# Differential attention block with gated convolution branch and output projection

A Trainium2 kernel in raw Bass, and a series of changes to it. Each change is traced through the code, then its result is given.

The kernel normalises and transposes 16 row tiles of `x` into `ht`, split into high and low float32r halves, and each projection is summed from three matmuls per contraction slice over such halves. TensorE then runs 28 projection tiles in blocks of 512 columns, in the order of `SEQ`; ScalarE writes the high half of a block into a `stage` buffer, VectorE the low half, and SyncE stores it to DRAM. Attention runs in rounds chosen by `by_plan`, with 64 gate units of 24 matmuls interleaved, and a merge and an output projection follow. All five engines have their own instruction streams, and only explicit semaphore counts order them: `proj_done`, `hi_done`, `dve_done` and `stored` for the projections, `first_in`, `unit_w`, `unit_done` and `gate_out` for the gates.

## The inputs

The reference program's inputs, by name, type and shape:

~~~text
x: float32 [1, 2048, 1024]
positions: int32 [1, 2048]
pre_norm_w: float32 [1, 1024]
w_in: float32 [1, 1024, 6144]
merge_bias: float32 [1, 2, 1024]
lambda_q1: float32 [1, 64]
lambda_k1: float32 [1, 64]
lambda_q2: float32 [1, 64]
lambda_k2: float32 [1, 64]
subln_w: float32 [1, 128]
w_att_out: float32 [1, 512, 1024]
conv_w: float32 [1, 3, 1, 512]
w_conv_out: float32 [1, 512, 1024]
w_out: float32 [1, 1024, 1024]
post_norm_w: float32 [1, 1024]
~~~

## The kernel

This version passes the check below. Parts that the changes do not touch are left out, as marked.

~~~python
from contextlib import ExitStack
import numpy as np
import concourse.bass as bass
import concourse.mybir as mybir
from concourse.alu_op_type import AluOpType as ALU
ACT = mybir.ActivationFunctionType
F32 = mybir.dt.float32
F32R = mybir.dt.float32r
I32 = mybir.dt.int32
AX_X = mybir.AxisListType.X
P = 128
D = 1024
S = 2048
KT = D // P
CHUNK_SHIFT = 6
VH = 4
SH = 2 * VH
HD = 64
VD = 128
WIDTH = 512
ROPE = HD // 4
HALF = ROPE // 2
REST = HD - ROPE
THETA = 500000.0
EPS = 1e-6
SUB_EPS = 1e-5
LAMBDA_INIT = 0.8 - 0.6
SCALE = HD ** -0.5
MASKED = -1e30
LOWEST = -3e38
BLK = 512
NB = S // BLK
NT = S // P
QPB = BLK // P
QK_TILES = 8
Z_TILES = 4
CONV_TILES = 16
GATE_TILES = 16
N_TILES = QK_TILES + Z_TILES + CONV_TILES + GATE_TILES
# ... lines 40 to 42 left out
LINE = QK_TILES + Z_TILES + CONV_TILES
CONV_P = Z_TILES
QK_P = CONV_P + CONV_TILES
PIECES = GATE_TILES + KT
QK_ORDER = (0, 4, 1, 5, 2, 6, 3, 7)
SEQ = [(p, b) for p in range(LINE - 2) for b in range(NB)] + [
    (p, b) for b in (1, 2, 3, 0) for p in (LINE - 2, LINE - 1)]
AT = {pb: i for i, pb in enumerate(SEQ)}
FIRST_PAIR_P = QK_P + 4
SLOTS = 14
TURN = (6.28125, 0.00193500518798828125, 3.01991693e-07)
ROUND = 1.5 * 2 ** 23
PI_BELOW = 3.1415925
TILES = VH * NT
PAIRS = TILES // 2
QB = 2 * P
UNITS = GATE_TILES * NB
PER_UNIT = 3 * KT
LEAD = 2 * PER_UNIT
K_IN, V_IN, Q_IN = 2 * 16, 2 * 16, 4 * 16
RING = 5
WO_AT = ((), (), (0,), (1,), (2,), (3,), (4, 5), (6, 7))
USES = 2 * KT + 2 * QPB
def tile_of(p):
    return p + Z0 if p < QK_P else QK_ORDER[p - QK_P]
def kind_of(p):
    return "z" if p < CONV_P else "conv" if p < QK_P else "qk"
def place_of(p):
    return p if p < CONV_P else (p - CONV_P) % 4 if p < QK_P else tile_of(p) % 4
# ... lines 72 to 77 left out
def segments(j):
# ... lines 79 to 83 left out
    return out
def stores_before(p):
    return NT // 4 + sum(stores_of(x) for x in range(p))
def stage_at(p, b):
    return (2, 3, 0, 1)[(AT[p, b] - AT[LINE - 2, 1]) % 4] if p >= LINE - 2 else b
def stored_before(p, b):
    return NT // 4 + sum(stores_of(x) for x, y in SEQ[:AT[p, b]] if stage_at(x, y) == stage_at(p, b))
def stored_in_all(i):
    return NT // 4 + sum(stores_of(x) for x, y in SEQ if stage_at(x, y) == i)
def done_at(p, b):
    return NT + AT[p, b] + 1
def x_place(i):
    return (i % 4, i // 4 + 1) if i < 8 else (i % 2, 3 + (i - 8) // 2)
def x_user_before(i):
    return None if i < 4 else i - 4 if i < 10 else i - 2
class Plan:
# ... lines 100 to 119 left out
    def tile(self, G):
        pair, i = divmod(G, NT)
        return pair, (NT - 1 - i if pair % 2 else i)
    def keys(self, G):
        return P * (self.tile(G)[1] + 1) if self.causal else S
    def chunks(self, G):
        n = self.keys(G)
        return [(c, min(BLK, n - c)) for c in range(0, n, BLK)]
    def masked(self, G, c):
        return not self.causal or c == self.chunks(G)[-1][0]
    def before(self, G):
        return sum(len(self.chunks(x)) for x in range(G))
    def masks_before(self, G):
        return sum(self.masked(x, c) for x in range(G) for c, _ in self.chunks(x))
    def slot(self, G, c):
        return c // BLK if G < TILES // 2 else NB - 1 - c // BLK
    def next_keys(self, G, c):
        return S - BLK - c if G // NT == 1 else c
    def uses(self, G, c):
        return c < self.keys(G)
    def first_use(self, G, c):
        return self.uses(G, c) and (G % NT == 0 or not self.uses(G - 1, c))
    def last_use(self, G, c):
        return self.uses(G, c) and (G % NT == NT - 1 or not self.uses(G + 1, c))
# ... lines 144 to 173 left out
def units_in(part):
    return range(part[0] // PER_UNIT, part[1] // PER_UNIT)
def build(nc, t):
    with ExitStack() as whole:
        def sem(name):
            return whole.enter_context(nc.semaphore(name))
        def held(name, shape, dt=F32, ctx=whole):
            return ctx.enter_context(nc.sbuf_tensor(name, shape, dt))
        def scratch(name, shape):
            return nc.dram_tensor(name, shape, F32, kind="Internal").ap()
        bank = [whole.enter_context(nc.psum_tensor(f"bank{i}", [P, 512], F32)) for i in range(8)]
# ... lines 185 to 286 left out
        def late_wa(m):
            wa[m] = held(f"wa{m}", [P, 2, KT, P], F32R, late)
        def late_br(k):
            br[k] = held(f"br{k}", [P, 2, BLK], F32R, late)
        def late_wo_hi(k):
            wo_hi[k] = held(f"wo_hi{k}", [P, D], F32R, late)
        def late_wo_lo(k):
            sub = ExitStack()
            wo_raw[k] = held(f"wo_raw{k}", [P, D], F32, sub)
            sub.close()
            wo_lo[k] = held(f"wo_lo{k}", [P, D], F32R, late)
        def late_ring(i):
            ring[i] = held(f"ring{i}", [P, BLK], F32, late)
# ... lines 300 to 364 left out
        pv_done, sq_done, ss_done, ln_done, r_done = (
            sem("pv_done"), sem("sq_done"), sem("ss_done"), sem("ln_done"), sem("r_done"))
        o_normed, o_gated, o_hi_done, o_lo_done = (
            sem("o_normed"), sem("o_gated"), sem("o_hi_done"), sem("o_lo_done"))
        att_stored = [sem(f"att_stored{i}") for i in range(2)]
        unit_w = [sem(f"unit_w{i}") for i in range(2)]
        first_in = [sem(f"first_in{i}") for i in range(2)]
        ht_in = [sem(f"ht_in{i}") for i in range(KT // 2)]
        ht_free, unit_done, gate_out = sem("ht_free"), sem("unit_done"), sem("gate_out")
        gate_stored = [sem(f"gate_stored{i}") for i in range(2)]
        wa_in = [sem(f"wa_in{i}") for i in range(4)]
        wo_in = [sem(f"wo_in{i}") for i in range(KT // 2)]
        wo_hi_done, wo_lo_done = sem("wo_hi_done"), sem("wo_lo_done")
        br_in = [sem(f"br_in{half}") for half in range(2)]
        post_in = sem("post_in")
        ring_loaded = [sem(f"ring_loaded{i}") for i in range(RING)]
        gate_ready = sem("gate_ready")
        y_done, y_gated, m_sum, m_hi_done, m_lo_done = (
# ... lines 383 to 388 left out
        def by_plan(eng, attend):
            eng.wait_ge(flag_ready, 1)
            causal = eng.value_load(causal_flag[0:1, 0:1], min_val=0, max_val=1)
            with eng.If(causal == 1):
                attend(Plan(True))
            with eng.Else():
                attend(Plan(False))
        def columns(i):
            return i // QPB, slice(i % QPB * P, (i % QPB + 1) * P)
        def h_slot(bb, k):
            i = (KT * bb + k) % SLOTS
            return ht[0][:, i] if i < KT else hx[i - KT][:]
        def unit_weights(u):
            return first_w[u] if u < 2 else w[u % 2]
        def pieces_at(p):
            q = 2 * (p - CONV_P)
            return (q, q + 1) if 0 <= q < PIECES else (None, None)
        def wa_group(m):
            return 0 if m < 3 else 1 if m == 3 else m // 2
        def ring_at(n, i):
            return (n * USES + i) % RING
        def ring_count(n, i):
            return (n * USES + i) // RING + 1
        def rows_before(n, i):
            return sum(x % USES >= 2 * KT for x in range((n * USES + i) % RING, n * USES + i, RING))
        @block.sync
        def _(sp):
            def load_x(i):
                before = x_user_before(i)
                if before is not None:
                    sp.wait_ge(x_normed, before + 1)
                sp.dma_start(x_in[x_place(i)[0]][:], t["x"][i * P:(i + 1) * P, :]).then_inc(x_loaded[x_place(i)[0]], 16)
# ... lines 421 to 436 left out
            sp.dma_start(rope_cols[:], t["rope_cols"]).then_inc(cols_in, 16)
            sp.dma_start(bias[:], t["bias"]).then_inc(cols_in, 16)
            sp.dma_start(conv_w[:], t["conv_w"]).then_inc(cols_in, 16)
            sp.dma_start(sub_w[:, 0:1], t["subln_w"]).then_inc(small_in, 16)
            sp.dma_start(qc[:].bitcast(I32), t["positions_by_tile"]).then_inc(small_in, 16)
            for i in range(NT):
# ... lines 443 to 445 left out
                sp.dma_start(v_s[:, i * P:(i + 1) * P, :].rearrange("s p e -> p s e"),
                             stage[i % 4][:]).then_inc(stored[i % 4], 16)
            sp.wait_ge(v_done, NT)
            sp.dma_start(cos_z[:].bitcast(I32), t["positions"].to_broadcast([P, S])).then_inc(pos_in, 16)
# ... lines 450 to 468 left out
            def store_piece(q):
                sp.wait_ge(piece_lo_done, q + 1)
                sp.dma_start(split_s[q], piece[q % 2][:].bitcast(F32)).then_inc(piece_stored[q % 2], 16)
            def before_tile(p):
                if p + 2 < LINE:
                    load_tile(p + 2)
                if p == 2:
                    sp.wait_ge(table_sin, 2)
                    sp.dma_start(rope_s[0], cos_z[:]).then_inc(table_stored, 16)
                    sp.dma_start(rope_s[1], sin_z[:]).then_inc(table_stored, 16)
                    sp.wait_ge(chunk_step, 4)
                    sp.dma_start(chunk_s, kc_z[0:1, :]).then_inc(table_stored, 16)
                if p == CONV_P - 1:
                    load_piece(0)
                if p == QK_P:
                    for s_ in piece_stored:
                        sp.wait_ge(s_, 16 * PIECES // 2)
                    sp.dma_start(cos_t[:], rope_s[0]).then_inc(table_in, 16)
                    sp.dma_start(sin_t[:], rope_s[1]).then_inc(table_in, 16)
            def store_block(p, b):
# ... lines 489 to 494 left out
                if kind == "z":
                    sp.dma_start(z_s[p * P:(p + 1) * P, cs], stage[st][:, 0, :]).then_inc(stored[st], 16)
                elif kind == "conv":
                    c0 = (p - CONV_P) // 4 * P
                    sp.dma_start(cv_s[:, c0:c0 + P, cs].rearrange("s p e -> p s e"), stage[st][:]
                                 ).then_inc(stored[st], 16)
                elif j:
                    for lo, hi, row in segments(j):
                        sp.dma_start(qk_s[tile_of(p) // 4, :, row:row + hi - lo, cs].rearrange("s p e -> p s e"),
                                     stage[st][lo:hi]).then_inc(stored[st], 16)
                else:
                    for half in range(2):
                        rows = qk_s[tile_of(p) // 4, half, :, cs].rearrange("(h r) n -> h r n", r=HD)
                        for a in range(2):
                            sp.dma_start(rows[:, a * HALF:(a + 1) * HALF, :], stage[st][a * HD:(a + 1) * HD, half, :]
                                         ).then_inc(stored[st], 16)
            for p in range(LINE - 2):
                qa, qb = pieces_at(p)
# ... lines 513 to 534 left out
            def load_q(plan, B):
                pair, ti = plan.tile(2 * B)
# ... lines 537 to 540 left out
                                     qk_s[0, half, pair * P:(pair + 1) * P, qs].rearrange("(h j) n -> j h n", h=2)
                                     ).then_inc(q_loaded[B % 2], 16)
            def load_unit(u):
                if u >= 4:
                    sp.wait_ge(unit_done, u - 1)
                sp.dma_start(unit_weights(u)[:].bitcast(F32),
                             split_s[u % GATE_TILES].rearrange("p s (k c) -> p s k c", k=KT)
                             ).then_inc(first_in[u] if u < 2 else unit_w[u % 2], 16)
            for p in (LINE - 2, LINE - 1):
                before_tile(p)
            for i, (p, b) in enumerate(SEQ[-2 * NB:]):
                store_block(p, b)
                if i == 1:
                    sp.wait_ge(proj_done, AT[LINE - 1, 1] + 1)
                    for s_ in stored:
                        sp.wait_ge(s_, 16 * stores_before(FIRST_PAIR_P))
                    sp.wait_ge(ht_stored, 16 * (NB - 1))
                    sp.wait_ge(table_stored, 48)
# ... lines 559 to 578 left out
            def store_gate(u):
                g, bb = u % GATE_TILES, u // GATE_TILES
                sp.wait_ge(gate_out, u + 1)
                sp.dma_start(gate_s[g * P:(g + 1) * P, bb * BLK:(bb + 1) * BLK], gate_st[u % 2][:]
                             ).then_inc(gate_stored[u % 2], 16)
            def load_h(bb, k):
                sp.dma_start(h_slot(bb, k).bitcast(F32), ht_s[bb - 1][:, k]).then_inc(ht_in[k // 2], 16)
            def store_att(plan, B):
                pair, ti = plan.tile(2 * B)
                sp.wait_ge(o_lo_done, B + 1)
                sp.dma_start(att_s[:, pair * VD:(pair + 1) * VD, ti // 2 * QB:ti // 2 * QB + QB]
                             .rearrange("s p e -> p s e"), o_st[B % 2][:]).then_inc(att_stored[B % 2], 16)
# ... lines 591 to 596 left out
            def load_wa(m):
                sp.dma_start(wa[m][:].bitcast(F32), split_s[GATE_TILES + m].rearrange("p s (k c) -> p s k c", k=KT)
                             ).then_inc(wa_in[wa_group(m)], 16)
            def ring_load(n, i):
# ... lines 601 to 614 left out
                else:
                    r0 = b * BLK + (i - 2 * KT) // 2 * P
                    src = t["x"][r0:r0 + P, (i % 2) * 512:(i % 2) * 512 + 512]
                sp.dma_start(ring[place][:], src).then_inc(ring_loaded[place], 16)
            def gates(part):
                for x in range(part[0], part[1]):
                    u, i = divmod(x, PER_UNIT)
                    bb, g = divmod(u, GATE_TILES)
                    if g == GATE_TILES - 1 and i == 5 and bb < NB - 1:
                        sp.wait_ge(ht_free, bb + 1)
                        for k in (6, 7):
                            load_h(bb + 1, k)
                    if i == PER_UNIT - 1:
                        if 4 <= u + 2 < UNITS:
                            load_unit(u + 2)
                        if u >= 1:
                            store_gate(u - 1)
                        if g % 2 == 1 and g < 12 and bb < NB - 1:
                            load_h(bb + 1, g // 2)
                        if u == 3 * GATE_TILES + 1:
                            for m in range(3):
                                load_wa(m)
            def attend(plan):
                gates((0, LEAD))
                for R in plan.rounds:
                    G = R + 1
# ... lines 641 to 646 left out
                    if R % 2 == 0 and 2 <= R <= TILES:
                        B = R // 2 - 1
                        if B >= 2:
                            sp.wait_ge(o_gated, B - 1)
                        pr, ti = plan.tile(2 * B)
                        sp.dma_start(z_in[B % 2][:], z_s[pr * VD:(pr + 1) * VD, ti // 2 * QB:ti // 2 * QB + QB]
                                     ).then_inc(z_loaded[B % 2], 16)
                    if R % 2 == 1 and 3 <= R <= TILES + 1:
                        B = (R - 3) // 2
# ... lines 656 to 689 left out
            def store_rows(n, o):
                sp.wait_ge(f_out, n * 8 + (o + 1))
                r0 = (NB - 1 - n) * BLK + o // 2 * P
                place = ring_at(n, 2 * KT + o)
                sp.dma_start(t["out"][r0:r0 + P, (o % 2) * 512:(o % 2) * 512 + 512],
                             ring[place][:]).then_inc(y_stored[place], 16)
            store_gate(UNITS - 1)
            sp.wait_ge(pv_done, PAIRS)
# ... lines 698 to 700 left out
            def load_wo(k):
                sp.dma_start(wo_raw[k][:], t["w_out"][k * P:(k + 1) * P, :]).then_inc(wo_in[k // 2], 16)
            load_wa(4)
            for s_ in att_stored:
# ... lines 705 to 741 left out
        def _(pool):
# ... lines 743 to 751 left out
            def attend(plan):
# ... lines 753 to 755 left out
                for G in range(TILES):
                    for i, (c, wide) in enumerate(plan.chunks(G)):
# ... lines 758 to 761 left out
                        nc.gpsimd.tensor_scalar(mask[m % 2][:, 0:wide], kc[:, c:c + wide],
                                                qc[:, plan.tile(G)[1]:plan.tile(G)[1] + 1],
# ... lines 764 to 768 left out
        def _(pe):
            def split_product(out, left, right, start=True, stop=True):
                nc.tensor.matmul(out, left[0], right[0], start=start, stop=False)
                nc.tensor.matmul(out, left[0], right[1], start=False, stop=False)
                return nc.tensor.matmul(out, left[1], right[0], start=False, stop=stop)
            def turn_x(i):
                pe.wait_ge(x_normed, i + 1)
                if i >= 2:
                    pe.wait_ge(ht_lo_done, 2 * (i - 1))
                for g in range(2):
                    for k in range(4):
                        mm = nc.tensor.transpose(bank[2 * (i % 2) + g][:, k * P:(k + 1) * P],
                                                 x_n[i % 2][:, (4 * g + k) * P:(4 * g + k + 1) * P], ident[:])
                    mm.then_inc(x_turned, 1)
            pe.wait_ge(consts_ready, 4)
            turn_x(0)
            turn_x(1)
            for i in range(NT):
                if i + 2 < NT:
                    turn_x(i + 2)
                pe.wait_ge(ht_lo_done, 2 * (i + 1))
                if i >= 4:
                    pe.wait_ge(dve_done, i - 3)
                b, cs = columns(i)
                for k in range(KT):
                    if i == 0 and k % 2 == 0:
                        pe.wait_ge(w_lo_done, k // 2 + 1)
                        pe.wait_ge(w_hi_done, k // 2 + 1)
                    mm = split_product(bank[4 + i % 4][:], (ht[b][:, k, 0, cs], ht[b][:, k, 1, cs]),
                                       (wv_hi[:, k, :], wv_lo[:, k, :]), k == 0, k == KT - 1)
                mm.then_inc(v_done, 1)
            for p, b in SEQ:
# ... lines 801 to 808 left out
            def attend(plan):
                def score(G, c, wide, h):
                    ti = plan.tile(G)[1]
# ... lines 812 to 834 left out
                def values(G, c, wide):
                    B = G // 2
# ... lines 837 to 855 left out
                def square_sums(B):
# ... lines 857 to 861 left out
                    for i in range(2):
                        q0 = QB + plan.tile(2 * B + i)[1] % 2 * P
# ... lines 864 to 866 left out
                def gates(part):
                    for x in range(part[0], part[1]):
                        u, i = divmod(x, PER_UNIT)
                        k, term = divmod(i, 3)
                        bb, g = divmod(u, GATE_TILES)
                        if i == 0:
                            if u < 2:
                                pe.wait_ge(first_in[u], 16)
                            else:
                                pe.wait_ge(unit_w[u % 2], 16 * (u // 2))
                            if u >= 2:
                                pe.wait_ge(gate_out, u - 1)
                        if bb and g == 0 and term == 0 and k % 2 == 0:
                            pe.wait_ge(ht_in[k // 2], 32 * bb)
                        mm = nc.tensor.matmul(bank[2 + u % 2][:], unit_weights(u)[:, term // 2, k, :],
                                              h_slot(bb, k)[:, term % 2, :], start=i == 0, stop=i == PER_UNIT - 1)
                        if i == PER_UNIT - 1:
                            mm.then_inc(unit_done, 1)
                        elif g == GATE_TILES - 1 and i == 5 and bb < NB - 1:
                            mm.then_inc(ht_free, 1)
                pe.wait_ge(dve_done, done_at(LINE - 2, 3))
# ... lines 888 to 942 left out
        def _(act):
            def norm_root(i):
                place, count = x_place(i)
                act.wait_ge(x_loaded[place], 16 * count)
                if i >= 2:
                    act.wait_ge(x_turned, 2 * (i - 1))
                nc.scalar.activation(x_n[i % 2][:], x_in[place][:], ACT.Square,
                                     accum_out=sums[:, 0, i:i + 1]).then_inc(x_squared, 1)
                act.wait_ge(x_squared, i + 1)
                nc.scalar.activation(sums[:, 1, i:i + 1], sums[:, 0, i:i + 1], ACT.Sqrt, bias=eps[:],
                                     scale=1.0 / D).then_inc(x_rooted, 1)
            def ht_split(i):
                b, cs = columns(i)
                for g in range(2):
                    act.wait_ge(x_turned, 2 * i + g + 1)
                    nc.scalar.activation(ht[b][:, 4 * g:4 * g + 4, 0, cs],
                                         bank[2 * (i % 2) + g][:].rearrange("p (k n) -> p k n", k=4), ACT.Copy
                                         ).then_inc(ht_hi_done, 1)
            def split_wv(r):
                act.wait_ge(wv_loaded[r], 16)
                nc.scalar.activation(wv_hi[:, 2 * r:2 * r + 2, :], wv_raw[r][:].rearrange("p (k c) -> p k c", k=2),
                                     ACT.Copy).then_inc(w_hi_done, 1)
            nc.scalar.preload_act_table_set("sqrt_and_others")
            act.wait_ge(consts_ready, 4)
# ... lines 967 to 975 left out
            norm_root(3)
            def tile_w(p):
                if p >= 2:
                    act.wait_ge(proj_done, (p - 1) * NB)
                act.wait_ge(raw_loaded[p % 2], 16 * (p // 2 + 1))
                nc.scalar.activation(w[p % 2][:, 0], raw[p % 2][:].rearrange("p (k c) -> p k c", k=KT), ACT.Copy
                                     ).then_inc(w_hi_done, 1)
            for i in range(NT):
                if i + 2 < NT:
                    ht_split(i + 2)
                if i + 4 < NT:
                    norm_root(i + 4)
                if i == NT - 2:
                    act.wait_ge(x_turned, 2 * NT)
                    tile_w(0)
                act.wait_ge(v_done, i + 1)
                if i >= 4:
                    act.wait_ge(stored[i % 4], 16 * (i // 4))
                nc.scalar.activation(stage[i % 4][:, 0, :].bitcast(F32R), bank[4 + i % 4][:], ACT.Copy
                                     ).then_inc(v_hi_out, 1)
            def split_piece(q):
                act.wait_ge(piece_loaded, 32 * (q + 1))
                if q >= 2:
                    act.wait_ge(piece_stored[q % 2], 16 * (q // 2))
                else:
                    act.wait_ge(table_stored, 48)
                nc.scalar.activation(piece[q % 2][:, 0], piece_raw[:], ACT.Copy).then_inc(piece_hi_done, 1)
            def before_tile(p):
                if p + 1 < LINE:
                    tile_w(p + 1)
                if p == 0:
                    act.wait_ge(cols_in, 48)
                    act.wait_ge(table_step, 14)
                    nc.scalar.activation(cos_z[:], cos_z[:], ACT.Sin).then_inc(table_sin, 1)
                    nc.scalar.activation(sin_z[:], sin_z[:], ACT.Sin, scale=rope_cols[:, 1:2]).then_inc(table_sin, 1)
            def put_out(p, b):
                kind, j = kind_of(p), place_of(p)
                bk = bank[4 * (p % 2) + b]
                st = stage_at(p, b)
                if kind == "conv" and j < 3:
                    return
                if not (kind == "qk" and j == 0):
                    act.wait_ge(proj_done, AT[p, b] + 1)
                if kind != "conv":
                    act.wait_ge(stored[st], 16 * stored_before(p, b))
                if kind == "z":
                    nc.scalar.activation(stage[st][:, 0, :], bk[:], ACT.Sigmoid).then_inc(sig_done, 1)
                elif kind == "conv":
                    if b >= 2:
                        act.wait_ge(dve_done, done_at(p, b - 2))
                    elif p > CONV_P + 3:
                        act.wait_ge(dve_done, done_at(p - 4, b + 2))
                    nth = (p - CONV_P) // 4 * NB + (b + 1)
                    nc.scalar.activation(tmp[b % 2][:], bk[:], ACT.Sigmoid).then_inc(sig_done, 1)
                    act.wait_ge(cv_done, nth)
                    nc.scalar.activation(stage[st][:, 0, :].bitcast(F32R), tmp[b % 2][:], ACT.Copy
                                         ).then_inc(hi_done, 1)
                elif j == 0:
                    act.wait_ge(rot_sum, (p - QK_P) * NB + (b + 1))
                    nc.scalar.activation(stage[st][:, 0, :].bitcast(F32R), tmp[0][:], ACT.Copy
                                         ).then_inc(hi_done, 1)
                else:
                    nc.scalar.activation(stage[st][:, 0, :].bitcast(F32R), bk[:], ACT.Copy
                                         ).then_inc(hi_done, 1)
            for p in range(LINE - 2):
                qa, qb = pieces_at(p)
                before_tile(p)
                if qa is not None:
                    split_piece(qa)
                for b in range(NB):
                    put_out(p, b)
                if qb is not None:
                    split_piece(qb)
            before_tile(LINE - 2)
            for p, b in SEQ[-2 * NB:]:
                put_out(p, b)
            nc.scalar.preload_act_table_set("natural_log_exp_and_others")
            act.wait_ge(lam_step, 2)
            nc.scalar.activation(lam[:, 4:6], lam[:, 2:4], ACT.Exp).then_inc(lam_step, 1)
            def attend(plan):
                def exps(G):
                    act.wait_ge(nb_ready, G + 1)
                    for h, e in enumerate((e1[G % 2], e2[G % 2])):
                        e = e[:, 0:plan.keys(G)]
                        nc.scalar.activation(e, e, ACT.Exp, bias=nbias[G % 2][:, h:h + 1], scale=SCALE,
                                             accum_out=esum[G % 2][:, h:h + 1]).then_inc(exp_done, 1)
                def at_split(G, c, wide):
# ... lines 1063 to 1065 left out
                    q0 = plan.tile(G)[1] % 2 * P
# ... lines 1067 to 1070 left out
                def square_o(B):
                    act.wait_ge(pv_done, B + 1)
                    if B:
                        act.wait_ge(ss_done, B)
                    nc.scalar.activation(o_sq[:], bank[7][:, 0:QB], ACT.Square).then_inc(sq_done, 1)
# ... lines 1076 to 1082 left out
                def o_split(B):
                    act.wait_ge(o_gated, B + 1)
                    if B >= 2:
                        act.wait_ge(att_stored[B % 2], 16 * (B // 2))
                    nc.scalar.activation(o_st[B % 2][:, 0, :].bitcast(F32R), o_n[:], ACT.Copy).then_inc(o_hi_done, 1)
                def gates(part):
                    for u in units_in(part):
                        act.wait_ge(unit_done, u + 1)
                        if u >= 2:
                            act.wait_ge(gate_stored[u % 2], 16 * (u // 2))
                        nc.scalar.activation(gate_st[u % 2][:], bank[2 + u % 2][:], ACT.Copy).then_inc(gate_out, 1)
                gates((0, LEAD))
                for R in plan.rounds:
# ... lines 1096 to 1102 left out
                            at_split(R - 1, *turned_part)
                        if R % 2 == 1 and 3 <= R <= TILES + 1 and j == min(2, len(steps) - 1):
                            inv_root((R - 3) // 2)
                        gates(part)
                    if 0 <= R + 1 < TILES:
                        exps(R + 1)
            by_plan(act, attend)
            def merge(n):
                def sigmoids(m):
                    for half in range(2):
                        o = 2 * m + half
                        act.wait_ge(ring_loaded[ring_at(n, o)], 16 * ring_count(n, o))
                        r = ring[ring_at(n, o)][:]
                        nc.scalar.activation(r, r, ACT.Sigmoid, bias=bias[:, half * KT + m:half * KT + m + 1]
                                             ).then_inc(gate_ready, 1)
                sigmoids(0)
                for m in range(KT):
                    if m + 1 < KT:
                        sigmoids(m + 1)
                    if n and m == 0:
                        act.wait_ge(f_done, n * 8)
                    act.wait_ge(m_sum, n * KT + (m + 1))
                    nc.scalar.activation(m_hi[:, m, :], ring[ring_at(n, 2 * m)][:], ACT.Copy).then_inc(m_hi_done, 1)
                    for k in WO_AT[m] if n == 0 else ():
                        act.wait_ge(wo_in[k // 2], 32)
                        nc.scalar.activation(wo_hi[k][:], wo_raw[k][:], ACT.Copy).then_inc(wo_hi_done, 1)
                for i in range(QPB):
                    for half in range(2):
                        o = 2 * i + half
                        act.wait_ge(f_done, n * 8 + (o + 1))
                        if n or o:
                            act.wait_ge(f_sq, n * 8 + o)
                        nc.scalar.activation(squares[:], bank[4 + o % 4][:], ACT.Square,
                                             accum_out=y_ss[i % 2][:, half:half + 1]).then_inc(f_sq, 1)
                    act.wait_ge(f_sum, n * QPB + (i + 1))
                    nc.scalar.activation(y_ss[i % 2][:, 3:4], y_ss[i % 2][:, 2:3], ACT.Sqrt, bias=eps[:],
                                         scale=1.0 / D).then_inc(f_root, 1)
# ... lines 1140 to 1142 left out
        def _(dve):
            def norm(i):
                dve.wait_ge(x_rooted, i + 1)
                nc.vector.reciprocal(sums[:, 2, i:i + 1], sums[:, 1, i:i + 1]).then_inc(x_recip, 1)
                dve.wait_ge(x_recip, i + 1)
                if i >= 2:
                    dve.wait_ge(x_turned, 2 * (i - 1))
                nc.vector.scalar_tensor_tensor(out=x_n[i % 2][:], in0=x_in[x_place(i)[0]][:], scalar=sums[:, 2, i:i + 1],
                                               in1=norm_w[:], op0=ALU.mult, op1=ALU.mult).then_inc(x_normed, 1)
            def ht_split(i):
                b, cs = columns(i)
                for g in range(2):
                    dve.wait_ge(ht_hi_done, 2 * i + g + 1)
                    nc.vector.tensor_tensor(ht[b][:, 4 * g:4 * g + 4, 1, cs],
                                            bank[2 * (i % 2) + g][:].rearrange("p (k n) -> p k n", k=4),
                                            ht[b][:, 4 * g:4 * g + 4, 0, cs].bitcast(F32), ALU.subtract
                                            ).then_inc(ht_lo_done, 1)
            dve.wait_ge(norm_in, 16)
            dve.wait_ge(consts_ready, 4)
            def split_wv(r):
                dve.wait_ge(w_hi_done, r + 1)
                nc.vector.tensor_tensor(wv_lo[:, 2 * r:2 * r + 2, :], wv_raw[r][:].rearrange("p (k c) -> p k c", k=2),
                                        wv_hi[:, 2 * r:2 * r + 2, :].bitcast(F32), ALU.subtract).then_inc(w_lo_done, 1)
            norm(0)
            split_wv(0)
            split_wv(1)
            ht_split(0)
            split_wv(2)
            split_wv(3)
            norm(1)
            ht_split(1)
            norm(2)
            norm(3)
            for i in range(NT):
                if i + 2 < NT:
                    ht_split(i + 2)
                if i + 4 < NT:
                    norm(i + 4)
                dve.wait_ge(v_hi_out, i + 1)
                nc.vector.tensor_tensor(stage[i % 4][:, 1, :].bitcast(F32R), bank[4 + i % 4][:],
                                        stage[i % 4][:, 0, :], ALU.subtract).then_inc(dve_done, 1)
            def tile_w(p):
                dve.wait_ge(w_hi_done, p + 5)
                nc.vector.tensor_tensor(w[p % 2][:, 1], raw[p % 2][:].rearrange("p (k c) -> p k c", k=KT),
                                        w[p % 2][:, 0].bitcast(F32), ALU.subtract).then_inc(w_lo_done, 1)
            def split_piece(q):
                dve.wait_ge(piece_hi_done, q + 1)
                nc.vector.tensor_tensor(piece[q % 2][:, 1], piece_raw[:], piece[q % 2][:, 0].bitcast(F32), ALU.subtract
                                        ).then_inc(piece_lo_done, 1)
# ... lines 1192 to 1194 left out
            def linked(ins):
                nonlocal step
                step += 1
                ins.then_inc(table_step, 1)
                dve.wait_ge(table_step, step)
            def reduce_angle(out, first):
                for part in TURN:
                    linked(nc.vector.scalar_tensor_tensor(out=out, in0=turns_z[:], scalar=-part,
                                                          in1=first if part == TURN[0] else out,
                                                          op0=ALU.mult, op1=ALU.add))
# ... lines 1205 to 1242 left out
            def before_tile(p):
                if 0 < p < LINE - 1:
                    tile_w(p + 1)
                if p == 1:
                    chunk_ids()
            def put_out(p, b):
                kind, j = kind_of(p), place_of(p)
                bk = bank[4 * (p % 2) + b]
                cs = slice(b * BLK, (b + 1) * BLK)
                hi, lo = stage[stage_at(p, b)][:, 0, :], stage[stage_at(p, b)][:, 1, :]
                nth = ((p - CONV_P) // 4 if kind == "conv" else p - QK_P) * NB + (b + 1)
                if kind == "conv" or j == 0:
                    dve.wait_ge(dve_done, done_at(p, b) - 1)
                if kind == "z":
                    dve.wait_ge(sig_done, p * NB + (b + 1))
                    nc.vector.tensor_tensor(hi, bk[:], hi, ALU.mult).then_inc(dve_done, 1)
                elif kind == "qk" and j > 0:
                    dve.wait_ge(hi_done, AT[p, b] - QK_P * NB + CONV_TILES + 1)
                    nc.vector.tensor_tensor(lo.bitcast(F32R), bk[:], hi, ALU.subtract).then_inc(dve_done, 1)
                elif kind == "qk":
                    if b == 0:
                        dve.wait_ge(table_in, 32)
                    dve.wait_ge(proj_done, AT[p, b] + 1)
                    nc.vector.tensor_tensor(tmp[0][:], bk[:], cos_t[:, cs], ALU.mult).then_inc(rot_cos, 1)
                    for a in (0, HD):
                        nc.vector.tensor_tensor(tmp[1][HD - a:P - a, :], bk[a:a + HD, :], sin_t[a:a + HD, cs],
                                                ALU.mult).then_inc(rot_sin, 1)
                    dve.wait_ge(rot_cos, nth)
                    dve.wait_ge(rot_sin, 2 * nth)
                    nc.vector.tensor_tensor(tmp[0][:], tmp[0][:], tmp[1][:], ALU.add).then_inc(rot_sum, 1)
                    dve.wait_ge(hi_done, AT[p, b] - QK_P * NB + CONV_TILES + 1)
                    nc.vector.tensor_tensor(lo.bitcast(F32R), tmp[0][:], hi, ALU.subtract).then_inc(dve_done, 1)
                elif j == 0:
                    dve.wait_ge(proj_done, AT[p, b] + 1)
                    nc.vector.tensor_copy(cu[:, 2 + b * BLK:2 + (b + 1) * BLK], bk[:]).then_inc(dve_done, 1)
                elif j == 1:
                    dve.wait_ge(proj_done, AT[p, b] + 1)
                    c = cu[:, 2 + b * BLK:2 + (b + 1) * BLK]
                    nc.vector.tensor_tensor(c, bk[:], c, ALU.mult).then_inc(dve_done, 1)
                elif j == 2:
                    it = (p - CONV_P) // 4
                    t0 = tmp[2][:]
                    x = [cu[:, b * BLK + d:(b + 1) * BLK + d] for d in range(3)]
                    tap = [conv_w[:, it, d:d + 1] for d in range(3)]
                    nc.vector.tensor_scalar(t0, x[0], tap[0], None, ALU.mult).then_inc(tap0, 1)
                    dve.wait_ge(tap0, nth)
                    nc.vector.scalar_tensor_tensor(out=t0, in0=x[1], scalar=tap[1], in1=t0, op0=ALU.mult,
                                                   op1=ALU.add).then_inc(tap1, 1)
                    dve.wait_ge(tap1, nth)
                    nc.vector.scalar_tensor_tensor(out=t0, in0=x[2], scalar=tap[2], in1=t0, op0=ALU.mult,
                                                   op1=ALU.add).then_inc(tap2, 1)
                    dve.wait_ge(tap2, nth)
                    dve.wait_ge(proj_done, AT[p, b] + 1)
                    dve.wait_ge(stored[b], 16 * stored_before(p, b))
                    nc.vector.tensor_tensor(lo, bk[:], t0, ALU.mult).then_inc(dve_done, 1)
                else:
                    t0 = tmp[b % 2][:]
                    dve.wait_ge(sig_done, Z_TILES * NB + nth)
                    nc.vector.tensor_tensor(t0, bk[:], t0, ALU.mult).then_inc(silu_done, 1)
                    dve.wait_ge(silu_done, nth)
                    nc.vector.tensor_tensor(t0, t0, lo, ALU.mult).then_inc(cv_done, 1)
                    dve.wait_ge(hi_done, nth)
                    nc.vector.tensor_tensor(lo.bitcast(F32R), t0, hi, ALU.subtract).then_inc(dve_done, 1)
            for p in range(LINE - 2):
                qa, qb = pieces_at(p)
# ... lines 1308 to 1326 left out
            dve.wait_ge(fills_ready, 2)
            dve.wait_ge(stored[3], 16 * stored_in_all(3))
            def attend(plan):
                def mask_max(G, c, wide, h):
# ... lines 1331 to 1365 left out
                def at_split(G, c, wide):
                    o = plan.before(G) + c // BLK
                    q0 = plan.tile(G)[1] % 2 * P
# ... lines 1369 to 1385 left out
                def o_split(B):
                    dve.wait_ge(o_hi_done, B + 1)
                    nc.vector.tensor_tensor(o_st[B % 2][:, 1, :].bitcast(F32R), o_n[:], o_st[B % 2][:, 0, :],
                                            ALU.subtract).then_inc(o_lo_done, 1)
# ... lines 1390 to 1408 left out
            for n in range(NB):
                for m in range(KT):
                    for half in range(2):
                        o = 2 * m + half
                        dve.wait_ge(gate_ready, n * 2 * KT + (o + 1))
                        dve.wait_ge(y_done, n * 2 * KT + (o + 1))
                        r = ring[ring_at(n, o)][:]
# ... lines 1416 to 1422 left out
                    for k in WO_AT[m] if n == 0 else ():
                        dve.wait_ge(wo_hi_done, k + 1)
                        nc.vector.tensor_tensor(wo_lo[k][:], wo_raw[k][:], wo_hi[k][:].bitcast(F32), ALU.subtract
                                                ).then_inc(wo_lo_done, 1)
                if n == 0:
                    dve.wait_ge(post_in, 16)
                for i in range(QPB):
                    ss = y_ss[i % 2]
                    def weigh(half):
                        bk = bank[4 + (2 * i + half) % 4][:]
                        nc.vector.tensor_tensor(bk, bk, post_w[:, half * 512:half * 512 + 512], ALU.mult
                                                ).then_inc(f_scaled, 1)
# ... lines 1435 to 1442 left out
                    for half in range(2):
                        o = 2 * i + half
                        place, count = ring_at(n, 2 * KT + o), ring_count(n, 2 * KT + o)
                        dve.wait_ge(f_scaled, n * 8 + (o + 1))
                        dve.wait_ge(ring_loaded[place], 16 * count)
                        nc.vector.scalar_tensor_tensor(out=ring[place][:], in0=bank[4 + o % 4][:], scalar=ss[:, 2:3],
                                                       in1=ring[place][:], op0=ALU.mult, op1=ALU.add
# ... lines 1450 to 1460 left out
def kernel(**inputs):
# ... lines 1462 to 1468 left out
    rope = np.stack([np.tile(freq, 2 * SH), np.repeat(np.float32([1, -1]), HD)], axis=1)
# ... lines 1470 to 1482 left out
    for name, value in arrays.items():
        value = np.ascontiguousarray(value)
        feed[f"in_{name}"] = value
        tensors[name] = nc.dram_tensor(f"in_{name}", value.shape, mybir.dt.from_np(value.dtype),
                                       kind="ExternalInput").ap()
    tensors["out"] = nc.dram_tensor("out_0", (S, D), F32, kind="ExternalOutput").ap()
# ... lines 1489 to 1492 left out
~~~

## The check

Each version is built for the chip and then run in the instruction-level simulator with its race detector on. The run must end, and the outputs must be finite and agree with the reference within bounds. A version can fail by a data race (a PSUM bank conflict among them), a semaphore race, a deadlock, NaN or inf, wrong values, a read of memory that it has not written, or a refusal by the build. The simulator fills memory that was never written with NaN and refuses most reads of bytes that still belong to an earlier tile.

## Change 1, to the kernel above

~~~diff
--- before.py
+++ after.py
@@ -1123,9 +1123,9 @@
                         act.wait_ge(f_done, n * 8)
                     act.wait_ge(m_sum, n * KT + (m + 1))
                     nc.scalar.activation(m_hi[:, m, :], ring[ring_at(n, 2 * m)][:], ACT.Copy).then_inc(m_hi_done, 1)
-                    for k in WO_AT[m] if n == 0 else ():
-                        act.wait_ge(wo_in[k // 2], 32)
-                        nc.scalar.activation(wo_hi[k][:], wo_raw[k][:], ACT.Copy).then_inc(wo_hi_done, 1)
+                    if n == 0:
+                        act.wait_ge(wo_in[m // 2], 32)
+                        nc.scalar.activation(wo_hi[m][:], wo_raw[m][:], ACT.Copy).then_inc(wo_hi_done, 1)
                 for i in range(QPB):
                     for half in range(2):
                         o = 2 * i + half
@@ -1159,19 +1159,15 @@
                                             ).then_inc(ht_lo_done, 1)
             dve.wait_ge(norm_in, 16)
             dve.wait_ge(consts_ready, 4)
-            def split_wv(r):
+            norm(0)
+            norm(1)
+            for r in range(4):
                 dve.wait_ge(w_hi_done, r + 1)
                 nc.vector.tensor_tensor(wv_lo[:, 2 * r:2 * r + 2, :], wv_raw[r][:].rearrange("p (k c) -> p k c", k=2),
                                         wv_hi[:, 2 * r:2 * r + 2, :].bitcast(F32), ALU.subtract).then_inc(w_lo_done, 1)
-            norm(0)
-            split_wv(0)
-            split_wv(1)
             ht_split(0)
-            split_wv(2)
-            split_wv(3)
-            norm(1)
+            norm(2)
             ht_split(1)
-            norm(2)
             norm(3)
             for i in range(NT):
                 if i + 2 < NT:
@@ -1249,7 +1245,8 @@
                 kind, j = kind_of(p), place_of(p)
                 bk = bank[4 * (p % 2) + b]
                 cs = slice(b * BLK, (b + 1) * BLK)
-                hi, lo = stage[stage_at(p, b)][:, 0, :], stage[stage_at(p, b)][:, 1, :]
+                hi, lo = stage[b][:, 0, :], stage[b][:, 1, :]
+                uses = stores_before(p) * 16
                 nth = ((p - CONV_P) // 4 if kind == "conv" else p - QK_P) * NB + (b + 1)
                 if kind == "conv" or j == 0:
                     dve.wait_ge(dve_done, done_at(p, b) - 1)
@@ -1293,7 +1290,7 @@
                                                    op1=ALU.add).then_inc(tap2, 1)
                     dve.wait_ge(tap2, nth)
                     dve.wait_ge(proj_done, AT[p, b] + 1)
-                    dve.wait_ge(stored[b], 16 * stored_before(p, b))
+                    dve.wait_ge(stored[b], uses)
                     nc.vector.tensor_tensor(lo, bk[:], t0, ALU.mult).then_inc(dve_done, 1)
                 else:
                     t0 = tmp[b % 2][:]
~~~

The change has ScalarE split `wo_raw[m]` at step `m`, reorders VectorE's opening `norm`, weight and `ht_split` work, and makes VectorE's `put_out` address `stage[b]` and wait by `stores_before(p)`. Two things are to be checked: whether every `wo_hi[m]` split follows its `wo_in` load and precedes VectorE's subtraction, and whether VectorE's `hi` and `lo` are the place that ScalarE fills and `store_block` stores, for every tile.

At step `m` ScalarE waits for `wo_in[m // 2]` at 32, the two 16s that `load_wo` gives a pair, and raises `wo_hi_done` to `m + 1`. VectorE still takes `k` from `WO_AT[m]`, 0 at step 2 up to 7 at step 7, and waits for `k + 1`. Every subtraction follows its split.

`stage_at(p, b)` is `b` for `p < 26`. Then `SEQ` has (26, 1) and (27, 1) at `AT` 104 and 105. ScalarE puts their high halves in `stage[2]` and `stage[3]`; VectorE's `hi` and `lo` are `stage[1]` for both. Both are "qk" tiles with `j` = 3, whose only wait is `hi_done`. ScalarE raises it for (27, 1) after `proj_done` and `stored[3]`, neither of which covers VectorE's write for (26, 1). VectorE writes `stage[1][:, 1, :]` twice with no wait on the first write between, and the Trainium skill (VectorE: DVE Perf Modes) says the drain after an instruction is no data fence. That is a data race.

The subtraction also reads a high half that ScalarE did not fill for that tile. Those wrong values would show only in the outputs, after the race.

Verdict: it fails with a data race.

Result: the version failed with a data race.

~~~text
RaceCondition: Single-core race (core 0)
WRITE(stage1) without proper synchronization with prior op WRITE(stage1) which is DVE instruction #382, but this WRITE is only synchronized with DVE instructions through #381.
Prior Instruction I-23422 : DVE TensorTensor wait:S[hi_done]>=41 out=[dt.float32r@stage1_set+512:[[1024, 128], [1, 512]]] in=[dt.float32@bank1_set:[[512, 128], [1, 512]], dt.float32@stage1_set:[[1024, 128], [1, 512]]] op=AluOpType.subtract  update:S[dve_done]++1
Current Instruction I-23424 : DVE TensorTensor wait:S[hi_done]>=42 out=[dt.float32r@stage1_set+512:[[1024, 128], [1, 512]]] in=[dt.float32@bank5_set:[[512, 128], [1, 512]], dt.float32@stage1_set:[[1024, 128], [1, 512]]] op=AluOpType.subtract  update:S[dve_done]++1
~~~

## Change 2, to the kernel above

~~~diff
--- before.py
+++ after.py
@@ -368,7 +368,6 @@
             sem("o_normed"), sem("o_gated"), sem("o_hi_done"), sem("o_lo_done"))
         att_stored = [sem(f"att_stored{i}") for i in range(2)]
         unit_w = [sem(f"unit_w{i}") for i in range(2)]
-        first_in = [sem(f"first_in{i}") for i in range(2)]
         ht_in = [sem(f"ht_in{i}") for i in range(KT // 2)]
         ht_free, unit_done, gate_out = sem("ht_free"), sem("unit_done"), sem("gate_out")
         gate_stored = [sem(f"gate_stored{i}") for i in range(2)]
@@ -544,8 +543,7 @@
                 if u >= 4:
                     sp.wait_ge(unit_done, u - 1)
                 sp.dma_start(unit_weights(u)[:].bitcast(F32),
-                             split_s[u % GATE_TILES].rearrange("p s (k c) -> p s k c", k=KT)
-                             ).then_inc(first_in[u] if u < 2 else unit_w[u % 2], 16)
+                             split_s[u % GATE_TILES].rearrange("p s (k c) -> p s k c", k=KT)).then_inc(unit_w[u % 2], 16)
             for p in (LINE - 2, LINE - 1):
                 before_tile(p)
             for i, (p, b) in enumerate(SEQ[-2 * NB:]):
@@ -870,10 +868,7 @@
                         k, term = divmod(i, 3)
                         bb, g = divmod(u, GATE_TILES)
                         if i == 0:
-                            if u < 2:
-                                pe.wait_ge(first_in[u], 16)
-                            else:
-                                pe.wait_ge(unit_w[u % 2], 16 * (u // 2))
+                            pe.wait_ge(unit_w[u % 2], 16 * (u // 2 + 1))
                             if u >= 2:
                                 pe.wait_ge(gate_out, u - 1)
                         if bb and g == 0 and term == 0 and k % 2 == 0:
~~~

The change removes `first_in` and lets all units, the first two included, signal and wait on `unit_w[u % 2]`, with the wait raised to `16 * (u // 2 + 1)`. Two things are to be checked: whether the raised counts match the increments that `load_unit` makes for every unit, and whether `unit_w[u % 2]` at that count means unit `u`'s own load has landed, for units 0 to 3 too.

`load_unit(u)` adds 16 to `unit_w[u % 2]` for each of the 64 units. Up to unit `u` there are `u // 2 + 1` loads of its parity: 1 at unit 0, 2 at unit 2, 32 at unit 62. The totals match the raised waits.

From unit 4, `sp.wait_ge(unit_done, u - 1)` holds load `u` until unit `u - 2` is finished, so TensorE has passed its earlier wait on that semaphore. Units 0 to 3 skip this under `if u >= 4`. SyncE's `gates` issues loads only from unit 4, so load 2 is issued outside it, and no line of `load_unit` holds it for TensorE's wait at unit 0.

Loads 0 and 2 can therefore be in flight together on `unit_w[0]`. The Trainium skill (DMA: Bandwidth & Descriptors) says that up to 16 engines post a load's increments separately, and that two transfers sharing a semaphore can fill a count between them. Unit 0's wait for 16 can be met by increments of either load, so it does not mean that `first_w[0]` has landed. Units 1 and 3 have the same fault on `unit_w[1]`. This is a semaphore race.

Verdict: it fails with a semaphore race.

Result: the version failed with a semaphore race.

~~~text
SemaphoreRace: SP (I-560) increments semaphore 195:unit_w0 from 16 to 32 and is not ordered after PE (I-6462)'s wait for it >= 16, which can be met by SP (I-537) (incremented it to 16) and also by this update: on hardware the wait may pass after either.
~~~

## Change 3, to the kernel above

~~~diff
--- before.py
+++ after.py
@@ -1011,15 +1011,14 @@
             def put_out(p, b):
                 kind, j = kind_of(p), place_of(p)
                 bk = bank[4 * (p % 2) + b]
-                st = stage_at(p, b)
                 if kind == "conv" and j < 3:
                     return
                 if not (kind == "qk" and j == 0):
                     act.wait_ge(proj_done, AT[p, b] + 1)
                 if kind != "conv":
-                    act.wait_ge(stored[st], 16 * stored_before(p, b))
+                    act.wait_ge(stored[b], 16 * stores_before(p))
                 if kind == "z":
-                    nc.scalar.activation(stage[st][:, 0, :], bk[:], ACT.Sigmoid).then_inc(sig_done, 1)
+                    nc.scalar.activation(stage[b][:, 0, :], bk[:], ACT.Sigmoid).then_inc(sig_done, 1)
                 elif kind == "conv":
                     if b >= 2:
                         act.wait_ge(dve_done, done_at(p, b - 2))
@@ -1028,14 +1027,14 @@
                     nth = (p - CONV_P) // 4 * NB + (b + 1)
                     nc.scalar.activation(tmp[b % 2][:], bk[:], ACT.Sigmoid).then_inc(sig_done, 1)
                     act.wait_ge(cv_done, nth)
-                    nc.scalar.activation(stage[st][:, 0, :].bitcast(F32R), tmp[b % 2][:], ACT.Copy
+                    nc.scalar.activation(stage[b][:, 0, :].bitcast(F32R), tmp[b % 2][:], ACT.Copy
                                          ).then_inc(hi_done, 1)
                 elif j == 0:
                     act.wait_ge(rot_sum, (p - QK_P) * NB + (b + 1))
-                    nc.scalar.activation(stage[st][:, 0, :].bitcast(F32R), tmp[0][:], ACT.Copy
+                    nc.scalar.activation(stage[b][:, 0, :].bitcast(F32R), tmp[0][:], ACT.Copy
                                          ).then_inc(hi_done, 1)
                 else:
-                    nc.scalar.activation(stage[st][:, 0, :].bitcast(F32R), bk[:], ACT.Copy
+                    nc.scalar.activation(stage[b][:, 0, :].bitcast(F32R), bk[:], ACT.Copy
                                          ).then_inc(hi_done, 1)
             for p in range(LINE - 2):
                 qa, qb = pieces_at(p)
~~~

The change makes ScalarE's `put_out` write `stage[b]` and wait on `stored[b]` for `stores_before(p)`, where it used `stage_at(p, b)` and `stored_before(p, b)`. Two things are to be checked: whether ScalarE's high half lies in the `stage` place that VectorE's `put_out` and `store_block` use for every tile, and whether the `stored[b]` count covers every earlier store out of the place written.

For `p < 26`, `stage_at(p, b)` is `b` and `stored_before(p, b)` equals `stores_before(p)`, so nothing changes there. The next block is (26, 1), at `AT` 104, where `stage_at` is 2. ScalarE now writes its high half to `stage[1]`, while VectorE's `hi` and `lo` are still `stage[2]`. The two engines use different places.

ScalarE's wait on `stored[1]` for `16 * stores_before(26)` covers the stores out of `stage[1]`. VectorE's branch for `j > 0` waits on `hi_done` alone. The last wait on `stored[2]` was ScalarE's own at (25, 2), for `16 * stores_before(25)`, which excludes that block's stores. Those stores read `stage[2]`, and VectorE writes `stage[2][:, 1, :]` for (26, 1) with nothing that orders the two. That is a data race.

Two more faults lie behind it. The subtraction uses the high half of (25, 2). At (27, 1) ScalarE also awaits tile 26's stores on `stored[1]`, though `stage_at` sends tile 26 through places 2 and 0 only. The race at `AT` 104 is met before either shows.

Verdict: it fails with a data race.

Result: the version failed with a data race.

~~~text
RaceCondition: Single-core race (core 0)
WRITE(stage2) without proper synchronization with prior op READ(stage2) that updates stored2 to 496, but this WRITE only waited on stored2 >= 480. The prior op is SDMA packets on HWDGE queue of SP (qSPDynamicHW) engines 0,1,2,3,4,5,6,7,8,9,10,11,12,13,14,15 (#252 on engine 0).
Prior Instruction I-493 :  SP DMACopy wait:S[dve_done]>=119 out=[dt.float32@qk_s_set+2458624:[[2048, 16], [1048576, 2], [1, 512]]] in=[dt.float32@stage2_set:[[1024, 16], [512, 2], [1, 512]]] queue=qSPDynamicHW mode=Copy oob_is_err=True cce_op=AluOpType.bypass single_packet=False ant_dge_precooked=True  update:S[stored2]+=16
[cut]
~~~

## Change 4, to the kernel above

~~~diff
--- before.py
+++ after.py
@@ -993,6 +993,13 @@
                     act.wait_ge(stored[i % 4], 16 * (i // 4))
                 nc.scalar.activation(stage[i % 4][:, 0, :].bitcast(F32R), bank[4 + i % 4][:], ACT.Copy
                                      ).then_inc(v_hi_out, 1)
+                if i + 2 < NT:
+                    ht_split(i + 2)
+                if i + 4 < NT:
+                    norm_root(i + 4)
+                if i == NT - 3:
+                    act.wait_ge(x_turned, 2 * NT)
+                    tile_w(0)
             def split_piece(q):
                 act.wait_ge(piece_loaded, 32 * (q + 1))
                 if q >= 2:
@@ -1049,6 +1056,13 @@
             before_tile(LINE - 2)
             for p, b in SEQ[-2 * NB:]:
                 put_out(p, b)
+            def sigmoids(n, m):
+                for half in range(2):
+                    o = 2 * m + half
+                    act.wait_ge(ring_loaded[ring_at(n, o)], 16 * ring_count(n, o))
+                    r = ring[ring_at(n, o)][:]
+                    nc.scalar.activation(r, r, ACT.Sigmoid, bias=bias[:, half * KT + m:half * KT + m + 1]
+                                         ).then_inc(gate_ready, 1)
             nc.scalar.preload_act_table_set("natural_log_exp_and_others")
             act.wait_ge(lam_step, 2)
             nc.scalar.activation(lam[:, 4:6], lam[:, 2:4], ACT.Exp).then_inc(lam_step, 1)
@@ -1106,19 +1120,15 @@
                         gates(part)
                     if 0 <= R + 1 < TILES:
                         exps(R + 1)
+                for m in range(2):
+                    sigmoids(0, m)
             by_plan(act, attend)
             def merge(n):
-                def sigmoids(m):
-                    for half in range(2):
-                        o = 2 * m + half
-                        act.wait_ge(ring_loaded[ring_at(n, o)], 16 * ring_count(n, o))
-                        r = ring[ring_at(n, o)][:]
-                        nc.scalar.activation(r, r, ACT.Sigmoid, bias=bias[:, half * KT + m:half * KT + m + 1]
-                                             ).then_inc(gate_ready, 1)
-                sigmoids(0)
+                if n:
+                    sigmoids(n, 0)
                 for m in range(KT):
-                    if m + 1 < KT:
-                        sigmoids(m + 1)
+                    if m + 1 < KT and (n or m):
+                        sigmoids(n, m + 1)
                     if n and m == 0:
                         act.wait_ge(f_done, n * 8)
                     act.wait_ge(m_sum, n * KT + (m + 1))
~~~

The change adds `ht_split`, `norm_root` and `tile_w(0)` calls after ScalarE's value copy in the `NT` loop, and moves merge's first two `sigmoids` calls to the end of `attend`. Two things are to be checked: whether `sigmoids` runs once for each `n` and `m`, in ring order, and whether `ht_hi_done`, `x_rooted` and `w_hi_done` advance once per piece of work, as their waiters count.

For `n` = 0, `attend` ends with `sigmoids(0, 0)` and `sigmoids(0, 1)`; `merge(0)` skips its leading call and the one at `m` = 0, and steps 1 to 6 call `m` = 2 to 7. For later `n`, 0 precedes the loop and steps 0 to 6 bring 1 to 7. One branch of `by_plan` runs, so each pair runs once and in ring order.

The calls at the top of the `NT` loop remain, so in iteration 0 ScalarE runs `ht_split(2)` twice. After the first run, VectorE's `ht_split(2)` passes `ht_hi_done` at 5 and reads `bank[0]`. ScalarE's second run waits on `x_turned` at 5, already met, and reads `bank[0]` again. The `v_done` before it comes from a product that waited for `ht_lo_done` at 2, which excludes VectorE's fifth subtraction. Nothing orders the two reads, and by the Trainium skill (PSUM — Partial Sum Buffer) two engines reading one bank and quadrant together collide.

The counts fail too: for each tile that the loop repeats, `ht_hi_done` rises by 4 instead of 2 and `x_rooted` by 2 instead of 1, and `tile_w(0)` runs in iterations 13 and 14. The bank conflict arises in iteration 0, before those extra counts mislead a waiter.

Verdict: it fails with a data race.

Result: the version failed with a data race.

~~~text
PsumBankConflict: PSUM bank conflict (core 0): Activation READ(bank0) and the earlier DVE READ(bank0) both use PSUM bank 0, partitions 0-31, and nothing orders them: the earlier instruction is DVE instruction #17 and engine Activation is only synchronized with DVE instructions through #14. Two engines may not access one 2048-byte PSUM bank within the same 32-partition quadrant at the same time, reads included and whether or not their bytes overlap (here partitions 0-127 on DVE and 0-127 on Activation): the bank is one single-ported RAM per partition and the hardware does not arbitrate. On trn2 the NEFF runs to completion and NRT reports TRAINIUM_NC_ERROR_TYPE_PSUM_COLLISION (NRT_EXEC_COMPLETED_WITH_ERR, code 1004), a colliding read can return corrupted data and a colliding Activation or DVE write is mostly dropped; measured for every pairing of a PE write, an Activation read or write and a DVE read or write in one block, clean across quadrants and across banks. Order the two with a semaphore wait, or put them on different banks. (neuron-cc's scheduler fences such pairs, in a pass concourse does not run; Tile serializes the accesses to each PSUM bank.)
[cut]
~~~

## Change 5, to the kernel above

~~~diff
--- before.py
+++ after.py
@@ -782,15 +782,17 @@
                     mm.then_inc(x_turned, 1)
             pe.wait_ge(consts_ready, 4)
             turn_x(0)
-            turn_x(1)
             for i in range(NT):
-                if i + 2 < NT:
-                    turn_x(i + 2)
-                pe.wait_ge(ht_lo_done, 2 * (i + 1))
+                if 2 <= i < NT - 1:
+                    turn_x(i + 1)
                 if i >= 4:
                     pe.wait_ge(dve_done, i - 3)
                 b, cs = columns(i)
                 for k in range(KT):
+                    if k % 4 == 0:
+                        pe.wait_ge(ht_lo_done, 2 * i + k // 4 + 1)
+                    if i < 2 and k == 4:
+                        turn_x(i + 1)
                     if i == 0 and k % 2 == 0:
                         pe.wait_ge(w_lo_done, k // 2 + 1)
                         pe.wait_ge(w_hi_done, k // 2 + 1)
~~~

The change issues TensorE's `turn_x` calls later, two of them inside a product's `k` loop, and splits the wait on `ht_lo_done` into one for each half of `k`. Two things are to be checked: whether `ht_lo_done` at `2 * i + k // 4 + 1` covers the `ht` slices read next, and whether the waits on `x_turned`, `x_normed`, `ht_lo_done` and `v_done` form no cycle under the new order.

VectorE's `ht_split(i)` raises `ht_lo_done` to `2 * i + 1` after the subtraction for `k` 0 to 3 and to `2 * i + 2` after `k` 4 to 7, each behind ScalarE's high half. The calls run in order of `i`. TensorE waits for `2 * i + 1` at `k` = 0 and for `2 * i + 2` at `k` = 4, so each slice is complete when read.

`turn_x` runs once for each of 0 to 15: 1 and 2 inside products 0 and 1, `i + 1` in iterations 2 to 14. It writes banks 0 to 3 and the products banks 4 to 7, so an open sum is untouched. `turn_x(1)` needs `norm(1)`, which VectorE issues after `ht_split(0)` and `split_wv(3)`; product 0's waits ask for nothing later. `turn_x(2)` needs `norm(2)`, issued after `ht_split(1)`.

In the loop, iteration `i` of ScalarE and VectorE needs `turn_x(i + 2)`, in TensorE's iteration `i + 1`. That comes after product `i` and needs `norm(i + 2)` and `ht_split(i)` (`ht_split(1)` for `turn_x(2)`), both from VectorE's iteration `i - 2` or before; product `i` needs `ht_split(i)` and `dve_done` at `i - 3`. No wait points forward, so no cycle forms.

Verdict: it passes the check.

Result: the version passed the check.
